# A change to a kernel

A Trainium2 kernel in Tile. Each change is traced through the code before it is run; then its result is given, and at the end why.

## The inputs

From the reference program:

~~~python
D_MODEL = 1024
BATCH = 1
SEQ = 1024
DEPTH = 1
CHUNK = 64
N_META = 16
Q_BLOCK = 128
EPS = 1e-6
NEG_INF = -1e30
ROPE_BASE = 10000.0
FOX_HEADS = 8
FOX_HEAD_DIM = D_MODEL // (2 * FOX_HEADS)
FOX_WIDTH = FOX_HEADS * FOX_HEAD_DIM
MLA_HEADS = 8
MLA_NOPE_DIM = 64
MLA_ROPE_DIM = 32
MLA_V_DIM = D_MODEL // (2 * MLA_HEADS)
MLA_Q_RANK = D_MODEL // 4
MLA_KV_RANK = D_MODEL // 8
MLA_QK_DIM = MLA_NOPE_DIM + MLA_ROPE_DIM
MLA_WIDTH = MLA_HEADS * MLA_V_DIM
D_MIX = FOX_WIDTH + MLA_WIDTH
IN_SPLITS = (FOX_WIDTH, FOX_WIDTH, FOX_WIDTH, FOX_HEADS, FOX_WIDTH,
             MLA_Q_RANK, MLA_KV_RANK, MLA_ROPE_DIM, MLA_WIDTH)
D_IN = sum(IN_SPLITS)
kernel_name = "hybrid_fox_mla_parallel_heads"
_drawn_inputs = setup_inputs
def setup_inputs(seed: int = 0) -> dict:
    key = jax.random.key(seed)
    ks = jax.random.split(key, 14)
    n = jax.random.normal
    f32 = jnp.float32
    return {
        "x": n(ks[0], (BATCH, SEQ, D_MODEL), f32),
        "meta": n(ks[1], (N_META, D_MODEL), f32),
        "norm_pre": 1.0 + 0.05 * n(ks[2], (DEPTH, D_MODEL), f32),
        "norm_post": 1.0 + 0.05 * n(ks[3], (DEPTH, D_MODEL), f32),
        "w_in": n(ks[4], (DEPTH, D_MODEL, D_IN), f32) * D_MODEL ** -0.5,
        "b_f": 2.0 + 0.5 * n(ks[5], (DEPTH, FOX_HEADS), f32),
        "q_norm": 1.0 + 0.05 * n(ks[6], (DEPTH, MLA_Q_RANK), f32),
        "w_uq": n(ks[7], (DEPTH, MLA_Q_RANK, MLA_HEADS * MLA_QK_DIM), f32) * MLA_Q_RANK ** -0.5,
        "kv_norm": 1.0 + 0.05 * n(ks[8], (DEPTH, MLA_KV_RANK), f32),
        "w_ukv": n(ks[9], (DEPTH, MLA_KV_RANK, MLA_HEADS * (MLA_NOPE_DIM + MLA_V_DIM)), f32) * MLA_KV_RANK ** -0.5,
        "w_out": n(ks[10], (DEPTH, D_MIX, D_MODEL), f32) * D_MIX ** -0.5,
    }
def setup_inputs(seed=0):
    import zlib
    import numpy as np
    out = dict(_drawn_inputs(seed))
    spreads = {}
    factors = {'q_norm': 5.054, 'kv_norm': 3.14}
    for name, (base, spread) in spreads.items():
        noise = np.random.default_rng([zlib.crc32(name.encode()), seed]).standard_normal(out[name].shape)
        drawn = base * np.exp(spread * noise) if base else spread * noise
        out[name] = __import__('jax').numpy.asarray(drawn.astype(out[name].dtype))
    for name, factor in factors.items():
        out[name] = (out[name] * factor).astype(out[name].dtype)
    return out
~~~

## The kernel

This version passes the check below.

~~~python
from collections import deque
from contextlib import ExitStack
from itertools import zip_longest
import concourse.bass as bass
import concourse.tile as tile
from concourse import mybir
from concourse._compat import with_exitstack
from concourse.masks import make_identity
F32 = mybir.dt.float32
F32R = mybir.dt.float32r
BF16 = mybir.dt.bfloat16
F16 = mybir.dt.float16
I32 = mybir.dt.int32
AF = mybir.ActivationFunctionType
ALU = mybir.AluOpType
AX = mybir.AxisListType
PSUM = bass.MemoryType.PSUM
DRAM = bass.MemoryType.DRAM
P = 128
D = 1024
S = 1024
NM = 16
L = NM + S
NC = D // P
NT = S // P
H = 8
HD = 64
EPS = 1e-6
MASKED = -(2.0**100)
PSCALE = 32768.0
CHUNKS = ((0, 346), (346, 346), (692, 348))
XA = NM + S // 2
XCHUNKS = ((0, 264), (264, 264), (XA, 512))
HALVES = ((0, 512), (512, 512))
COL_FQ, COL_FK, COL_FV, COL_F, COL_FG = 0, 512, 1024, 1536, 1544
COL_CQ, COL_CKV, COL_KR, COL_MG = 2056, 2312, 2440, 2472
@with_exitstack
def hybrid_kernel(ctx, tc, x, meta, norm_pre, norm_post, w_in, b_f, q_norm, w_uq, kv_norm, w_ukv, w_out,
                  rope_nat, rope_q, out):
    nc = tc.nc
    V, A, G, T, SY = nc.vector, nc.scalar, nc.gpsimd, nc.tensor, nc.sync
    def pool(name, bufs=1, space=None, side=None):
        kw = {}
        if space is not None:
            kw["space"] = space
        if side is not None:
            kw["side"] = side
        st = ExitStack()
        return st.enter_context(tc.tile_pool(name=name, bufs=bufs, **kw)), st
    dram, dram_st = pool("dram", space=DRAM)
    ctx.enter_context(dram_st)
    lat_d = dram.tile([2, 4, P, L], F32, name="lat_d")
    vm_d = dram.tile([NT + 1, P, H, 2, HD], F16, name="vm_d")
    og_d = dram.tile([8, P, S], F32, name="og_d")
    mg_d = dram.tile([4, P, S], F32, name="mg_d")
    cum_d = dram.tile([2, H, L], F32, name="cum_d")
    y_d = dram.tile([6, P, D], F32, name="y_d")
    const, const_st = pool("const")
    ctx.enter_context(const_st)
    ident = const.tile([P, P], F32, name="ident")
    make_identity(nc, ident)
    ident16 = const.tile([P, P], BF16, name="ident16")
    V.tensor_copy(ident16, ident)
    tri = const.tile([P, P], BF16, name="tri")
    G.memset(tri, 0.0)
    G.affine_select(tri, tri, pattern=[[-1, P]], compare_op=ALU.is_ge, fill=MASKED, base=0, channel_multiplier=1)
    blk = const.tile([P, 64], BF16, name="blk")
    G.memset(blk, 0.0)
    G.memset(blk[0:64, :], MASKED)
    zo = const.tile([P, 2], F32, name="zo")
    G.memset(zo, 0.0)
    G.memset(zo[64:65, 1:2], 1.0)
    G.memset(zo[96:97, 1:2], 1.0)
    def fill(eng, t, p0, p1, n, k):
        (A.copy if eng is A else eng.tensor_copy)(t[p0:p1, 0:n], zo[p0:p1, k : k + 1].to_broadcast([p1 - p0, n]))
    eps_t = const.tile([P, 1], F32, name="eps_t")
    V.memset(eps_t, EPS)
    tiny = const.tile([P, 1], F32, name="tiny")
    G.memset(tiny, 1e-30)
    ones16 = const.tile([P, P], BF16, name="ones16")
    G.memset(ones16, 1.0)
    inv_f = const.tile([P, 4], F32, name="inv_f")
    inv_m = const.tile([P, 4], F32, name="inv_m")
    gcol = const.tile([P, NC], F32, name="gcol")
    gq = const.tile([P, 2], F32, name="gq")
    gkv = const.tile([P, 1], F32, name="gkv")
    bf = const.tile([P, H], F32, name="bf")
    warm = const.tile([P, 1], F32, name="warm")
    A.activation(warm, eps_t, AF.Sqrt)
    V_pool, V_st = pool("vp", side="left")
    ctx.enter_context(V_st)
    Vt = V_pool.tile([P, NT + 1, H + 1, 2, HD], F16, name="Vt")
    xb_pool, xb_st = pool("xb", side="right")
    ctx.enter_context(xb_st)
    xBh = xb_pool.tile([P, NC, S // 2], F32R, name="xBh")
    xBl = xb_pool.tile([P, NC, S // 2], F32R, name="xBl")
    fw, fw_st = pool("fw", bufs=2, side="right")
    ctx.enter_context(fw_st)
    xa_pool, xat_st = pool("xat", side="right")
    xAh = xa_pool.tile([P, NC, XA], F32R, name="xAh")
    xAl = xa_pool.tile([P, NC, XA], F32R, name="xAl")
    def xT(lo, c, c0, n):
        t, o = (((xAh, xAl), 0), ((xBh, xBl), XA))[c0 >= XA]
        return t[lo][:, c, c0 - o : c0 - o + n]
    def split(raw, hi, lo, hi_eng, lo_eng):
        if hi_eng is A:
            A.copy(hi, raw)
        else:
            hi_eng.tensor_copy(hi, raw)
        lo_eng.tensor_tensor(lo, raw, hi.bitcast(F32), ALU.subtract)
    def rsqrt_mean(pl, ss, n, tag):
        sd = pl.tile([P, n], F32, name="sd", tag=f"sd{tag}", bufs=2)
        A.activation(sd, ss, AF.Sqrt, bias=eps_t)
        r0 = pl.tile([P, n], F32, name="r0", tag=f"r0{tag}", bufs=2)
        V.reciprocal(r0, sd)
        v = pl.tile([P, n], F32, name="v", tag=f"v{tag}", bufs=2)
        V.tensor_scalar(v, ss, EPS, -0.5, ALU.add, ALU.mult)
        V.tensor_tensor(v, v, r0, ALU.mult)
        V.tensor_tensor(v, v, r0, ALU.mult)
        r = pl.tile([P, n], F32, name="r", tag=f"r{tag}", bufs=2)
        V.scalar_tensor_tensor(r, v, 1.5, r0, ALU.add, ALU.mult)
        return r
    a2, a2_st = pool("a2", side="left")
    a1, a1_st = pool("a1", side="left")
    xa, xa_st = pool("xa", side="right")
    xs, xs_st = pool("xs", bufs=2, side="right")
    ps_a, ps_a_st = pool("ps_a", bufs=4, space=PSUM)
    ps_t, ps_t_st = pool("ps_t", bufs=4, space=PSUM)
    xTmh = xa.tile([P, NC, P], F32R, name="xTmh")
    xTml = xa.tile([P, NC, P], F32R, name="xTml")
    rnat = xa.tile([P, NT + 1, 64], F32, name="rnat")
    fnat = xa.tile([P, NT + 1, H], F32, name="fnat")
    W1 = 424
    w1h = a1.tile([P, NC, W1], F32R, name="w1h")
    w1l = a1.tile([P, NC, W1], F32R, name="w1l")
    w2h = a2.tile([P, NC, 512], F32R, name="w2h")
    w2l = a2.tile([P, NC, 512], F32R, name="w2l")
    wv = w_in[0].rearrange("(c p) n -> p c n", p=P)
    gB = xa.tile([P, D], F32, name="gB")
    wkv = w_ukv[0].rearrange("p (h k d) -> p k h d", k=2, d=HD)
    wv_h = xa.tile([P, H, HD], F32R, name="wv_h")
    wv_l = xa.tile([P, H, HD], F32R, name="wv_l")
    scale_f = xa.tile([P, 512], BF16, name="scale_f")
    scale_m = xa.tile([P, 512], BF16, name="scale_m")
    def load_ukv(k, hi, lo, pl, tag):
        raw = pl.tile([P, 2, H, HD], F32, name="wkr", tag=tag, bufs=2)[:, 0]
        SY.dma_start(raw, wkv[:, k], allow_slow_non_contiguous=True)
        V.tensor_scalar(raw, raw, gkv, None, ALU.mult)
        split(raw, hi, lo, A, V)
        return raw
    xts = {}
    def load_x(t):
        if t < 4:
            xt = xs.tile([P, D], F32, name=f"xt{t}", tag="xt")
        else:
            xt = fw.tile([P, D], F32, name=f"xt{t}", tag="wr", bufs=2)
        if t == 0:
            G.memset(xt[0:96, :], 0.0)
            SY.dma_start(xt[96:112, :], meta)
            SY.dma_start(xt[112:128, :], meta)
        else:
            SY.dma_start(xt, x[0, (t - 1) * P : t * P, :])
        xts[t] = xt
    raws = deque()
    def load_w(k, cols):
        pl, tag = ((fw, "wr"), (xa, "wr2"))[k % 2]
        raw = pl.tile([P, 2, 512], F32, name="wraw", tag=tag, bufs=2)
        o = 0
        for c0, n in cols:
            SY.dma_start(raw[:, :, o : o + n], wv[:, 2 * (k % 4) : 2 * (k % 4) + 2, c0 : c0 + n],
                         allow_slow_non_contiguous=True)
            o += n
        raws.append(raw)
    def load_w1(k):
        load_w(k, ((COL_CQ, 416), (COL_F, 8)))
    def load_w2(k):
        load_w(k, ((COL_FV, 512),))
    def split_w1(k):
        raw = raws.popleft()
        split(raw[:, :, 0:W1], w1h[:, 2 * k : 2 * k + 2, :], w1l[:, 2 * k : 2 * k + 2, :], A, V)
    def split_w2(k):
        raw = raws.popleft()
        split(raw, w2h[:, 2 * k : 2 * k + 2, :], w2l[:, 2 * k : 2 * k + 2, :], V, G)
        for c in range(2 * k, 2 * k + 2):
            sq = xa.tile([P, 512], BF16, name="sq", tag="sq", bufs=2)
            A.activation(sq, raw[:, c - 2 * k, :], AF.Square, scale=gcol[:, c : c + 1])
            T.matmul(wsum, ones16, sq, start=c == 0, stop=c == NC - 1)
    def xh(t, c):
        return xTmh[:, c, :] if t == 0 else xT(0, c, NM + (t - 1) * P, P)
    def xl(t, c):
        return xTml[:, c, :] if t == 0 else xT(1, c, NM + (t - 1) * P, P)
    def natural_groups(pss, wh, wl, lo, n, c0=0, c1=NC):
        for c in range(c0, c1):
            for t, ps in pss:
                o = ps[:, lo : lo + n]
                T.matmul(o, xh(t, c), wh[:, c, lo : lo + n], start=c == 0, stop=False)
                T.matmul(o, xh(t, c), wl[:, c, lo : lo + n], start=False, stop=False)
                T.matmul(o, xl(t, c), wh[:, c, lo : lo + n], start=False, stop=c == NC - 1)
    def norm(t):
        xt = xts[t]
        junk = xa.tile([P, D], BF16, name="junk", tag="vs", bufs=2)
        ss = xs.tile([P, 1], F32, name="ss", tag="ssx", bufs=2)
        A.activation(junk, xt, AF.Square, scale=D**-0.5, accum_out=ss)
        r = rsqrt_mean(xs, ss, 1, "x")
        V.scalar_tensor_tensor(xt, xt, r, gB, ALU.mult, ALU.mult)
    def turn(t):
        xt = xts.pop(t)
        for g in range(2):
            pt = ps_t.tile([P, 4, P], F32, name="pt", tag="pt")
            for k in range(4):
                c = 4 * g + k
                T.transpose(pt[:, k, :], xt[:, c * P : (c + 1) * P], ident)
            sl = slice(4 * g, 4 * g + 4)
            if t == 0:
                split(pt, xTmh[:, sl, :], xTml[:, sl, :], A, V)
                split(pt[:, :, 112:128], xAh[:, sl, 0:NM], xAl[:, sl, 0:NM], A, V)
            else:
                split(pt, xT(0, sl, NM + (t - 1) * P, P), xT(1, sl, NM + (t - 1) * P, P), A, V)
    def split_v(src, scale, hi, lo):
        vs = xa.tile([P, H, HD], F32, name="vs", tag="vs", bufs=2)
        V.tensor_tensor(vs, src.rearrange("p (h d) -> p h d", d=HD), scale.rearrange("p (h d) -> p h d", d=HD), ALU.mult)
        A.copy(hi, vs)
        G.tensor_tensor(lo, vs, hi, ALU.subtract)
    def column_scales(ss, n, scale):
        b = xa.tile([P, 512], F32, name="bound", tag="vs", bufs=2)
        A.activation(b, ss, AF.Sqrt, scale=float(n), bias=tiny)
        bits = b.bitcast(I32)
        V.tensor_scalar(bits, bits, 0x7F800000, None, ALU.bitwise_and)
        V.tensor_scalar(bits, bits, -1.0, float(268 << 23), ALU.mult, ALU.add)
        V.tensor_copy(scale, b)
    def inverse_scales(scale, inv):
        pt = ps_t.tile([P, 4], F32, name="pinv", tag="pt")
        for k in range(4):
            T.matmul(pt[:, k : k + 1], scale[:, k * P : (k + 1) * P], ident16[:, 0:1], start=True, stop=True)
        V.tensor_scalar(inv.bitcast(I32), pt.bitcast(I32), -1.0, float(254 << 23), ALU.mult, ALU.add)
    def psa(name):
        return ps_a.tile([P, 512], F32, name=name, tag="psa")
    def latents(t):
        ps = psa("ps1")
        lo = 256 if t == 0 else 0
        natural_groups([(t, ps)], w1h, w1l, lo, W1 - lo)
        latents_out(t, ps)
    def latents_out(t, ps):
        nt = xs.tile([P, 448], F32, name="nt", tag="nt", bufs=1)
        junk = xa.tile([P, D], BF16, name="junk2", tag="vs", bufs=2)
        ss = xs.tile([P, 2], F32, name="ss2", tag="ss2", bufs=2)
        if t > 0:
            A.activation(junk[:, 0:256], ps[:, 0:256], AF.Square, scale=1.0 / 16.0, accum_out=ss[:, 0:1])
        else:
            V.memset(ss[:, 0:1], 1.0)
        A.activation(junk[:, 0:128], ps[:, 256:384], AF.Square, scale=P**-0.5, accum_out=ss[:, 1:2])
        r = rsqrt_mean(xs, ss, 2, "l")
        if t > 0:
            V.tensor_scalar(nt[:, 0:256], ps[:, 0:256], r[:, 0:1], 96.0**-0.5, ALU.mult, ALU.mult)
        V.tensor_scalar(nt[:, 256:384], ps[:, 256:384], r[:, 1:2], None, ALU.mult)
        kr = xs.tile([P, 40], F32, name="kr", tag="kr", bufs=2)
        V.tensor_copy(kr, ps[:, 384:424])
        t1 = xs.tile([P, 32], F32, name="t1", tag="t1", bufs=2)
        G.tensor_tensor(t1, kr[:, 0:32], rnat[:, t, 0:32], ALU.mult)
        t2 = xs.tile([P, 32], F32, name="t2", tag="t2", bufs=2)
        G.tensor_tensor(t2[:, 0:16], kr[:, 16:32], rnat[:, t, 32:48], ALU.mult)
        G.tensor_tensor(t2[:, 16:32], kr[:, 0:16], rnat[:, t, 48:64], ALU.mult)
        G.tensor_tensor(nt[:, 384:416], t1, t2, ALU.add)
        G.tensor_tensor(nt[:, 416:448], t1, t2, ALU.add)
        G.tensor_copy(fnat[:, t, :], kr[:, 32:40])
        nts[t] = nt
    nts, lts = {}, {}
    def latents_T(t):
        nt = nts.pop(t)
        b0 = 2 if t == 0 else 0
        pt = ps_t.tile([P, 4, P], F32, name="pl", tag="pt")
        for b, c0 in ((0, 0), (1, 128), (2, 256), (3, 320)):
            if b >= b0:
                T.transpose(pt[:, b, :], nt[:, c0 : c0 + P], ident)
        lat = xs.tile([P, 2, 4, P], F32R, name="lat", tag="lat", bufs=1)
        split(pt[:, b0:, :], lat[:, 0, b0:, :], lat[:, 1, b0:, :], A, V)
        if t == 0:
            for k in range(2):
                SY.dma_start(lat_d[k, 2:4, :, 0:NM].rearrange("b p k -> p b k"), lat[:, k, 2:4, 112:128].bitcast(F32))
        else:
            SY.dma_start(lat_d[:, :, :, NM + (t - 1) * P : NM + t * P].rearrange("h b p k -> p h b k"), lat.bitcast(F32))
        lts[t] = lat[:, 0, 2, :], lat[:, 1, 2, :]
    def latents_V(t):
        lh, ll = lts.pop(t)
        pv = ps_a.tile([P, 512], F32, name="pv", tag="psa")
        T.matmul(pv, lh, wv_h.rearrange("p h d -> p (h d)"), start=True, stop=False)
        T.matmul(pv, lh, wv_l.rearrange("p h d -> p (h d)"), start=False, stop=False)
        T.matmul(pv, ll, wv_h.rearrange("p h d -> p (h d)"), start=False, stop=True)
        vm = xs.tile([P, H, 2, HD], F16, name="vm", tag="vm", bufs=1)
        split_v(pv, scale_m, vm[:, :, 0, :], vm[:, :, 1, :])
        SY.dma_start(vm_d[t], vm)
    def values_out(t, ps):
        split_v(ps, scale_f, Vt[:, t, 1 : H + 1, 0, :], Vt[:, t, 1 : H + 1, 1, :])
    def values(t):
        ps = psa("ps2")
        natural_groups([(t, ps)], w2h, w2l, 0, 512)
        values_out(t, ps)
    load_x(1)
    SY.dma_start(gB, norm_pre[0:1, :].to_broadcast([P, D]))
    load_x(2)
    for k in range(4):
        load_w1(k)
    SY.dma_start(gcol, norm_pre[0].rearrange("(c p) -> p c", p=P), allow_slow_non_contiguous=True)
    for k in range(4):
        load_w2(k)
    norm(1)
    norm(2)
    split_w1(0)
    split_w1(1)
    turn(1)
    split_w1(2)
    turn(2)
    split_w1(3)
    load_x(0)
    load_x(3)
    SY.dma_start(gkv, kv_norm[0].rearrange("(c p) -> p c", p=P), allow_slow_non_contiguous=True)
    SY.dma_start(gq, q_norm[0].rearrange("(c p) -> p c", p=P), allow_slow_non_contiguous=True)
    SY.dma_start(bf, b_f[0:1, :].to_broadcast([P, H]))
    SY.dma_start(rnat, rope_nat.rearrange("t p c -> p t c"))
    l1, l2 = psa("l1"), psa("l2")
    natural_groups([(1, l1), (2, l2)], w1h, w1l, 0, W1)
    wsum = ps_t.tile([P, 512], F32, name="wsum", tag="pt")
    split_w2(0)
    latents_out(1, l1)
    split_w2(1)
    v1, v2 = psa("v1"), psa("v2")
    vgs = [(1, v1), (2, v2)]
    natural_groups(vgs, w2h, w2l, 0, 512, 0, 2)
    latents_T(1)
    latents_out(2, l2)
    split_w2(2)
    natural_groups(vgs, w2h, w2l, 0, 512, 2, 4)
    norm(0)
    split_w2(3)
    norm(3)
    natural_groups(vgs, w2h, w2l, 0, 512, 4, 6)
    latents_T(2)
    turn(0)
    load_x(4)
    natural_groups(vgs, w2h, w2l, 0, 512, 6, 8)
    column_scales(wsum, D, scale_f)
    values_out(1, v1)
    values_out(2, v2)
    wvr = load_ukv(1, wv_h, wv_l, fw, "wr")
    usq = xa.tile([P, 512], BF16, name="usq", tag="sq", bufs=2)
    A.activation(usq, wvr.rearrange("p h d -> p (h d)"), AF.Square)
    latents(0)
    usum = ps_t.tile([P, 512], F32, name="usum", tag="pt")
    T.matmul(usum, ones16, usq, start=True, stop=True)
    column_scales(usum, P, scale_m)
    turn(3)
    latents_V(1)
    latents_V(2)
    inverse_scales(scale_f, inv_f)
    inverse_scales(scale_m, inv_m)
    order = [1, 2, 0] + list(range(3, NT + 1))
    load_x(5)
    for k in range(3, NT + 1):
        t = order[k]
        if k + 1 <= NT:
            norm(t + 1)
        latents(t)
        if k + 3 <= NT:
            load_x(t + 3)
        latents_T(order[k - 1])
        values(order[k - 1])
        if k + 1 <= NT:
            turn(t + 1)
        latents_V(order[k - 1])
    latents_T(NT)
    values(NT)
    latents_V(NT)
    FN = [P, NT + 1, H]
    z = xa.tile(FN, F32, name="z")
    V.tensor_tensor(z, fnat, bf.unsqueeze(1).to_broadcast(FN), ALU.add)
    na = xa.tile(FN, F32, name="na")
    V.scalar_tensor_tensor(na, z, -1.0, z, ALU.mult, ALU.min)
    ee = xa.tile(FN, F32, name="ee")
    A.activation(ee, na, AF.Exp)
    uu = xa.tile(FN, F32, name="uu")
    V.tensor_scalar(uu, ee, 1.0, None, ALU.add)
    lu = xa.tile(FN, F32, name="lu")
    A.activation(lu, uu, AF.Ln)
    V.scalar_tensor_tensor(ee, uu, 1.0, ee, ALU.subtract, ALU.subtract)
    V.reciprocal(uu, uu)
    V.tensor_tensor(ee, ee, uu, ALU.mult)
    V.tensor_tensor(lu, lu, ee, ALU.subtract)
    V.scalar_tensor_tensor(lu, z, 0.0, lu, ALU.min, ALU.subtract)
    A.activation(warm, lu[:, 0, 0:1], AF.Exp)
    a1_st.close()
    pad, pad_st = pool("pad", side="left")
    pad.tile([P, 8 * L - NC * D + 64], F32, name="pad")
    cu, cu_st = pool("cu", side="left")
    zt = cu.tile([H, L], F32, name="zt")
    for g in range(3):
        pf = ps_t.tile([P, 4, P], F32, name="pf", tag="pt")
        tt = [t for t in range(4 * g, 4 * g + 4) if t <= NT]
        for k, t in enumerate(tt):
            T.transpose(pf[0:H, k, :], lu[:, t, :], ident)
        if g == 0:
            A.copy(zt[:, 0:NM], pf[0:H, 0, 112:128])
        k0 = 1 if g == 0 else 0
        n = len(tt) - k0
        c0 = NM + (tt[k0] - 1) * P
        A.copy(zt[:, c0 : c0 + n * P], pf[0:H, k0 : k0 + n, :])
    ncum = cu.tile([H, L], F32, name="ncum")
    ones = cu.tile([H, L], F32, name="ones")
    G.memset(ones, 1.0)
    V.tensor_tensor_scan(ncum, ones, zt, 0.0, ALU.mult, ALU.subtract)
    chi = cu.tile([H, L], F32R, name="chi")
    clo = cu.tile([H, L], F32R, name="clo")
    split(ncum, chi, clo, V, V)
    for k, src in enumerate((chi, clo)):
        SY.dma_start(cum_d[k], src.bitcast(F32))
    ps_t_st.close()
    ps_a_st.close()
    xs_st.close()
    xa_st.close()
    cu_st.close()
    pad_st.close()
    a2_st.close()
    stp, stp_st = pool("stp", side="left")
    ctx.enter_context(stp_st)
    at, at_st = pool("at", side="left")
    ctx.enter_context(at_st)
    ps_g, ps_g_st = pool("ps_g", bufs=2, space=PSUM)
    ps_s, ps_s_st = pool("ps_s", bufs=2, space=PSUM)
    ps_1, ps_1_st = pool("ps_1", bufs=1, space=PSUM)
    ps_o, ps_o_st = pool("ps_o", bufs=1, space=PSUM)
    for st in (ps_g_st, ps_s_st, ps_1_st, ps_o_st):
        ctx.enter_context(st)
    NBLK = 2 * (NT + 1) + 2
    STEPS = ((7, 0), (6, 1), (5, 2), (4, 3))
    ST = [[stp.tile([P, L], F32R, name=f"st{b}{k}") for k in range(4)] for b in range(2)]
    jobs = deque()
    agenda = {}
    now = [0]
    evacs = deque()
    credit = [0.0]
    def later(n, fn):
        agenda.setdefault(now[0] + n, []).append(fn)
    class Operands:
        def __init__(self, kind, load, parts, first=0):
            self.kind, self.load, self.parts, self.first, self.loaded = kind, load, parts, first, None
    def add_job(head, cost, gen, operands=None):
        jobs.append((head, cost, gen, operands))
    def prepare():
        seen = {}
        for j in list(jobs)[:10]:
            o = j[3]
            if o is None:
                continue
            s = seen.setdefault(o.kind, [])
            if o not in s:
                s.append(o)
            k = s.index(o)
            if k < 3 - (o.kind == "q") and o.loaded is None and now[0] >= o.first:
                o.load()
                o.loaded = now[0]
            if k < 2 and o.loaded is not None and o.parts and (now[0] > o.loaded or j is jobs[0]):
                o.parts()
                o.parts = None
    def work(head, amount):
        credit[0] += amount
        prepare()
        while jobs and jobs[0][0] <= head and credit[0] > 0.0:
            prepare()
            c = next(jobs[0][2], None)
            if c is None:
                jobs.popleft()
                prepare()
            else:
                credit[0] -= c
    def evacuate():
        while evacs:
            evacs.popleft()()
    def evacuate_later(fn):
        evacuate()
        evacs.append(fn)
    avs = ps_o.tile([P, 2, 2, HD], F32, name="avs")
    LAG = 3
    NPH = 3
    phs = [at.tile([P, NBLK * P], F16, name=f"ph{k}", tag=f"ph{k}", bufs=1) for k in range(NPH)]
    for ph in phs:
        G.memset(ph, 0.0)
    def scores(i, passes, mask, mask_w, s1):
        W = NM + P * (i + 1)
        s3 = None
        if i < 3:
            sf = s1
            pieces = [(sf[:, 112 : 112 + W], 0, W)]
        else:
            s2 = ps_s.tile([P, 2, 512], F32, name="s2", tag="s2")
            sf = s2.rearrange("p a b -> p (a b)")
            pieces = [(s2[:, 0, 112:512], 0, 400), (s2[:, 1, 0 : min(512, W - 400)], 400, min(512, W - 400))]
        if i == NT - 1:
            s3 = s1[:, 384:512]
            pieces.append((s3, 912, P))
        for pi, (o, k0, w) in enumerate(pieces):
            last = pi == len(pieces) - 1
            for q, (sta, mov) in enumerate(passes):
                T.matmul(o, sta[:, i * P : (i + 1) * P], mov[:, k0 : k0 + w],
                         start=q == 0, stop=q == len(passes) - 1 and not last)
            if last:
                T.matmul(o[:, w - mask_w : w], ident16, mask, start=False, stop=True)
        return sf, s3
    def peaks(i, sf, s3):
        W = NM + P * (i + 1)
        nb = at.tile([P, 2], F32, name="nb", tag="nb", bufs=4)
        if s3 is None:
            V.tensor_reduce(nb[:, 0:1], sf[:, 112 : 112 + W], AX.X, ALU.max, negate=True)
        else:
            V.tensor_reduce(nb[:, 0:1], sf[:, 112:1024], AX.X, ALU.max, negate=True)
            V.tensor_reduce(nb[:, 1:2], s3, AX.X, ALU.max, negate=True)
            V.tensor_tensor(nb[:, 0:1], nb[:, 0:1], nb[:, 1:2], ALU.min)
        return nb
    def exponentials(i, sf, s3, nb, pr, sums):
        W = NM + P * (i + 1)
        if s3 is None:
            A.activation(pr, sf[:, 112 : 112 + W], AF.Exp, bias=nb[:, 0:1], accum_out=sums[:, i : i + 1])
        else:
            A.activation(pr[:, 0:912], sf[:, 112:1024], AF.Exp, bias=nb[:, 0:1], accum_out=sums[:, i : i + 1])
            A.activation(pr[:, 912:L], s3, AF.Exp, bias=nb[:, 0:1], accum_out=sums[:, NT : NT + 1])
    def high(i, pr, ph):
        W = NM + P * (i + 1)
        A.activation(ph[:, 112 : 112 + W], pr, AF.Copy, scale=PSCALE)
    def low(i, pr, ph):
        n = i + 1
        W = NM + P * n
        V.scalar_tensor_tensor(ph[:, P + P * n : P + 2 * P * n], pr[:, NM:W], PSCALE, ph[:, P : P + P * n],
                               ALU.mult, ALU.subtract)
        V.scalar_tensor_tensor(ph[:, 96:112], pr[:, 0:NM], PSCALE, ph[:, 112:128], ALU.mult, ALU.subtract)
    def weighted(av, i, pT, vh):
        n = i + 1
        avf = av.rearrange("p t d -> p (t d)")
        for j in range(n + 1):
            p0 = 96 if j == 0 else 0
            T.matmul(avf, pT[p0:P, j, :], Vt[p0:P, j, vh].rearrange("p t d -> p (t d)"), start=j == 0, stop=False)
        for j in range(1, n + 1):
            T.matmul(avf[:, 0:HD], pT[:, n + j, :], Vt[:, j, vh, 0], start=False, stop=j == n)
    def head_end(onat, hh, sums):
        V.tensor_tensor(sums[:, NT - 1 : NT], sums[:, NT - 1 : NT], sums[:, NT : NT + 1], ALU.add)
        rs = at.tile([P, NT], F32, name="rs", tag="rs", bufs=2)
        V.reciprocal(rs, sums[:, 0:NT])
        V.tensor_scalar(rs, rs, 0.5 / PSCALE, None, ALU.mult)
        o = onat[:, :, hh * HD : (hh + 1) * HD]
        G.tensor_tensor(o, o, rs.unsqueeze(2).to_broadcast([P, NT, HD]), ALU.mult)
    extras = {}
    gates = {}
    def pair_end(onat, inv, pr_i, dst=None):
        def half(z):
            ps = ps_g.tile([P, 512], F32, name="pso", tag="g")
            for k in range(4):
                T.transpose(ps[:, k * P : (k + 1) * P], onat[:, 4 * z + k, :], ident)
            og = at.tile([P, 512], F32, name="og", tag="og", bufs=2)
            V.scalar_tensor_tensor(og, ps, inv, gates[pr_i, z], ALU.mult, ALU.mult)
            if dst is None:
                SY.dma_start(og_d[pr_i][:, z * 512 : (z + 1) * 512], og)
            else:
                split(og, dst[0][:, z * 512 : (z + 1) * 512], dst[1][:, z * 512 : (z + 1) * 512], A, V)
        for z in range(2):
            extras[now[0] + 1 + z] = lambda z=z: half(z)
    def extra():
        fn = extras.pop(now[0], None)
        if fn is not None:
            fn()
    steps = {}
    def step(first):
        now[0] += 1
        n = now[0]
        if first is not None:
            (ia, ib), passes, mask, mask_w, sums = first[0:5]
            s1 = ps_1.tile([P, 512], F32, name="s1", tag="s1") if ib < 3 else None
            sc = [scores(i, passes, mask, mask_w, s1) for i in (ia, ib)]
            nbs = [peaks(i, *x) for i, x in zip((ia, ib), sc)]
            wa, wb = NM + P * (ia + 1), NM + P * (ib + 1)
            pr = at.tile([P, wa + wb], F32, name="pr", tag="pr", bufs=2)
            prs = pr[:, 0:wa], pr[:, wa : wa + wb]
            for i, x, nb, p in zip((ia, ib), sc, nbs, prs):
                exponentials(i, *x, nb, p, sums)
            b0 = (1 + 2 * (ia + 1)) * P
            ph = phs[n % NPH]
            steps[n] = dict(t=(ia, ib), pr=prs, ph=ph, phs=(ph, ph[:, b0:]), b0=b0 // P, rest=first[5:])
        evacuate()
        prev = steps.get(n - 1)
        if prev is not None:
            for i, p, h in zip(prev["t"], prev["pr"], prev["phs"]):
                low(i, p, h)
            prev["pT"] = at.tile([P, NBLK, P], F16, name="pT", tag="pT", bufs=3)
            SY.dma_start_transpose(prev["pT"], prev["ph"])
        if first is not None:
            for i, p, h in zip((ia, ib), prs, steps[n]["phs"]):
                high(i, p, h)
        for fn in agenda.pop(n, ()):
            fn()
        old = steps.pop(n - LAG, None)
        if old is not None:
            (ia, ib), o, pT = old["t"], old["b0"], old["pT"]
            vh, onat, hh, after = old["rest"]
            weighted(avs[:, 1], ia, pT[:, 0:o, :], vh)
            weighted(avs[:, 0], ib, pT[:, o:, :], vh)
            V.tensor_reduce(onat[:, ib : ia + 1 : ia - ib, hh * HD : (hh + 1) * HD], avs.rearrange("p i t d -> p i d t"),
                            AX.X, ALU.add)
            if after is not None:
                after()
    def run_head(head, vh, hh, passes, mask, mask_w, onat, after):
        sums = at.tile([P, NT + 1], F32, name="sums", tag="sums", bufs=2)
        def end():
            head_end(onat, hh, sums)
            if after is not None:
                after()
        total = sum(j[1] for j in jobs if j[0] == head)
        for k, tiles in enumerate(STEPS):
            step((tiles, passes, mask, mask_w, sums, vh, onat, hh, end if k == len(STEPS) - 1 else None))
            work(head, 0.6 * total / len(STEPS))
            extra()
            work(head, 0.4 * total / len(STEPS))
        credit[0] = 1e9
        work(head, 0.0)
        credit[0] = 0.0
        evacuate()
        assert not jobs or jobs[0][0] > head
    wvw = w_in[0].rearrange("(c p) n -> p c n", p=P)
    def load_w(segs, w):
        def load():
            raw = fw.tile([P, NC, P], F32, name="wr", tag="wr", bufs=2)
            o = 0
            for c0, n in segs:
                SY.dma_start(raw[:, :, o : o + n], wvw[:, :, c0 : c0 + n], allow_slow_non_contiguous=True)
                o += n
            w.append(raw)
        def parts():
            hi = fw.tile([P, NC, P], F32R, name="wh", tag="wh")
            lo = fw.tile([P, NC, P], F32R, name="wl", tag="wl")
            split(w[0], hi, lo, A, G)
            w[:] = hi, lo
        return Operands("w", load, parts)
    def chan_group(ps, w, c0, n):
        hi, lo = w
        for c in range(NC):
            T.matmul(ps[:, 0:n], hi[:, c, :], xT(0, c, c0, n), start=c == 0, stop=False)
            T.matmul(ps[:, 0:n], hi[:, c, :], xT(1, c, c0, n), start=False, stop=False)
            T.matmul(ps[:, 0:n], lo[:, c, :], xT(0, c, c0, n), start=False, stop=c == NC - 1)
            if c in (1, 3, 5):
                yield n / 400.0
    lp, lp_st = pool("lp", side="left")
    ck = [lp.tile([P, L], F32R, name=f"ck{k}") for k in range(2)]
    rq_t = lp.tile([P, S], F32, name="rq_t")
    wk_h = lp.tile([P, H, HD], F32R, name="wk_h")
    wk_l = lp.tile([P, H, HD], F32R, name="wk_l")
    def load_latent(dst, k, b, p0=0):
        SY.dma_start(dst.bitcast(F32), lat_d[k, b, p0:P, L - dst.shape[1] :])
    for b in range(2):
        QS, KS, Q2, K2 = ST[b]
        fill((A, V)[b], Q2, 64, 128, L, 1)
        fill((A, V)[b], K2, 64, 128, L, 0)
    def fox_proj(h):
        QS, KS, Q2, K2 = ST[h % 2]
        w = []
        def gen():
            for k in range(2):
                SY.dma_start(K2[64 + 32 * k : 65 + 32 * k, :].bitcast(F32), cum_d[k][h : h + 1, :])
            for c0, n in XCHUNKS:
                ps = ps_g.tile([P, 512], F32, name="psq", tag="g")
                yield from chan_group(ps, w, c0, n)
                q0 = max(c0, NM)
                qs = slice(q0 - NM, c0 + n - NM)
                pq = ps[0:64, q0 - c0 : n]
                pk = ps[64:128, 0:n]
                ks = slice(c0, c0 + n)
                A.activation(QS[0:64, qs], pq, AF.Copy, scale=0.125)
                A.activation(Q2[0:64, qs], pq, AF.Copy, scale=0.125)
                A.copy(KS[0:64, ks], pk)
                A.copy(KS[64:128, ks], pk)
                def evac(pq=pq, pk=pk, qs=qs, ks=ks):
                    V.scalar_tensor_tensor(QS[64:128, qs], pq, 0.125, QS[0:64, qs].bitcast(F32), ALU.mult, ALU.subtract)
                    V.tensor_tensor(K2[0:64, ks], pk, KS[0:64, ks].bitcast(F32), ALU.subtract)
                evacuate_later(evac)
                yield n / 400.0
        return 10.4, gen(), load_w(((COL_FQ + h * HD, HD), (COL_FK + h * HD, HD)), w)
    onat = None
    def gate_job(kind, p4, zs):
        w = []
        prep = load_w((((COL_FG, COL_MG)[kind == "m"] + p4 * P, P),), w)
        def gen():
            for z in zs:
                ps = ps_g.tile([P, 512], F32, name="psg", tag="g")
                yield from chan_group(ps, w, NM + 512 * z, 512)
                e = at.tile([P, 512], F32, name="ge", tag="ge", bufs=1)
                A.activation(e, ps, AF.Tanh, scale=0.5)
                if kind == "f":
                    def evac(e=e, ps=ps, z=z):
                        gates[p4, z] = g = at.tile([P, 512], F32, name="gate", tag="gate", bufs=3)
                        V.scalar_tensor_tensor(g, e, 1.0, ps, ALU.add, ALU.mult)
                else:
                    def evac(e=e, ps=ps, z=z):
                        V.scalar_tensor_tensor(e, e, 1.0, ps, ALU.add, ALU.mult)
                        SY.dma_start(mg_d[p4][:, 512 * z : 512 * z + 512], e)
                evacuate_later(evac)
                yield 1.3
        return 5.15 * len(zs), gen(), prep
    GATES = ((("f", 0, (0, 1)),), (("m", 0, (0,)), ("m", 1, (0,))), (("f", 1, (0, 1)),), (("m", 2, (0,)), ("m", 3, (0,))),
             (("f", 2, (0, 1)),), (("m", 0, (1,)),), (("f", 3, (0, 1)),))
    def fox_jobs(h):
        add_job(h, *fox_proj(h + 1))
        for g in GATES[h]:
            add_job(h, *gate_job(*g))
    add_job(-1, *fox_proj(0))
    fox_jobs(0)
    work(-1, 3.0)
    now[0] += 1
    work(-1, 1e9)
    credit[0] = 0.0
    evacuate()
    def mla_k(pair):
        def gen(c0, n):
            ps = ps_g.tile([P, 512], F32, name="psk", tag="g")
            hi = wk_h[:, 2 * pair : 2 * pair + 2, :].rearrange("p h d -> p (h d)")
            lo = wk_l[:, 2 * pair : 2 * pair + 2, :].rearrange("p h d -> p (h d)")
            T.matmul(ps[:, 0:n], hi, ck[0][:, c0 : c0 + n], start=True, stop=False)
            T.matmul(ps[:, 0:n], hi, ck[1][:, c0 : c0 + n], start=False, stop=False)
            T.matmul(ps[:, 0:n], lo, ck[0][:, c0 : c0 + n], start=False, stop=True)
            dst = [[t[0:64, c0 : c0 + n] for t in KS3[KSET[2 * pair + b]]] for b in range(2)]
            for b in range(2):
                A.copy(dst[b][0], ps[64 * b : 64 * b + 64, 0:n])
            def evac():
                for b in range(2):
                    V.tensor_tensor(dst[b][1], ps[64 * b : 64 * b + 64, 0:n], dst[b][0].bitcast(F32), ALU.subtract)
            evacuate_later(evac)
            yield 0.8
        return [(0.8, gen(c0, n), None) for c0, n in CHUNKS]
    wkr = []
    def load_wk():
        wkr.append(at.tile([P, 512], F32, name="wkr", tag="og", bufs=2).rearrange("p (h d) -> p h d", d=HD))
        SY.dma_start(wkr[0], wkv[:, 0], allow_slow_non_contiguous=True)
        SY.dma_start(rq_t, rope_q)
    def split_wk():
        V.tensor_scalar(wkr[0], wkr[0], gkv, None, ALU.mult)
        split(wkr[0], wk_h, wk_l, A, V)
    with tc.manual_schedule(engines={mybir.EngineType.PE}):
        for h in range(H - 1):
            pr_i, hh = divmod(h, 2)
            if h == H - 3:
                for k in range(2):
                    later(1 + k, lambda k=k: load_latent(ck[k], k, 2))
                later(3, load_wk)
                later(4, split_wk)
            if hh == 0:
                onat = at.tile([P, NT, P], F32, name="onat", tag="onat", bufs=2)
            if h < H - 2:
                fox_jobs(h + 1)
            else:
                add_job(H - 1, *gate_job("m", 1, (1,)))
                k0 = mla_k(0)
                add_job(H - 1, *k0[0])
            QS, KS, Q2, K2 = ST[h % 2]
            run_head(h, h + 1, hh, ((QS, KS), (Q2, K2)), tri, P, onat,
                     (lambda o=onat, p=pr_i: pair_end(o, inv_f[:, p : p + 1], p)) if hh else None)
        xat_st.close()
        mp, mp_st = pool("mp", side="right")
        cqh = mp.tile([P, 2, S], F32R, name="cqh")
        cql = mp.tile([P, 2, S], F32R, name="cql")
        KS3 = [(ST[0][2], ST[0][3]), (mp.tile([P, L], F32R, name="kh2"), mp.tile([P, L], F32R, name="kl2")),
               (ST[1][2], ST[1][3])]
        KSET = (0, 1, 2, 0, 1, 2, 1, 0)
        def load_values(t0, t1):
            for t in range(t0, t1):
                SY.dma_start(Vt[:, t, 0:H], vm_d[t])
        wqv = w_uq[0].rearrange("(c p) (h e) -> p c h e", p=P, e=96)
        def mla_q(h):
            QH, QL = ST[h % 2][0:2]
            w = []
            def load():
                raw = mp.tile([P, 2, P], F32, name="wqr", tag="wqr", bufs=1)
                SY.dma_start(raw[:, :, 0:96], wqv[:, :, h, :], allow_slow_non_contiguous=True)
                SY.dma_start(raw[:, :, 96:112], wqv[:, :, h, 80:96], allow_slow_non_contiguous=True)
                SY.dma_start(raw[:, :, 112:128], wqv[:, :, h, 64:80], allow_slow_non_contiguous=True)
                w.append(raw)
            def parts():
                raw = w[0]
                hi = mp.tile([P, 2, P], F32R, name="wqh", tag="wqh", bufs=2)
                lo = mp.tile([P, 2, P], F32R, name="wql", tag="wql", bufs=2)
                for c in range(2):
                    G.tensor_scalar(raw[:, c, :], raw[:, c, :], gq[:, c : c + 1], None, ALU.mult)
                split(raw, hi, lo, G, G)
                w[:] = hi, lo
            def gen(c0, n):
                hi, lo = w
                ps = ps_g.tile([P, 512], F32, name="psq", tag="g")
                for c in range(2):
                    T.matmul(ps, hi[:, c, :], cqh[:, c, c0 : c0 + n], start=c == 0, stop=False)
                    T.matmul(ps, hi[:, c, :], cql[:, c, c0 : c0 + n], start=False, stop=False)
                    T.matmul(ps, lo[:, c, :], cqh[:, c, c0 : c0 + n], start=False, stop=c == 1)
                def evac():
                    qt = mp.tile([P, 512], F32, name="qt", tag="qt", bufs=1)
                    V.tensor_tensor(qt, ps, rq_t[:, c0 : c0 + n], ALU.mult)
                    split(qt, QH[:, c0 : c0 + n], QL[:, c0 : c0 + n], A, G)
                evacuate_later(evac)
                yield 1.3
            o = Operands("q", load, parts)
            return [(1.3, gen(c0, n), o) for c0, n in HALVES]
        wo_v = w_out[0].rearrange("(c p) n -> p c n", p=P)
        def load_wo(c, hl):
            raw = fw.tile([P, 2, 512], F32, name="wor", tag="wr", bufs=2)
            SY.dma_start(raw, wo_v[:, c, :].rearrange("p (z n) -> p z n", z=2))
            def fn():
                hi, lo = (t[:, 2 * (c % 4) : 2 * (c % 4) + 2, :] for t in hl)
                split(raw, hi, lo, A, G)
                for z in range(2):
                    wos[c, z] = hi[:, z, :], lo[:, z, :]
            later(1, fn)
        def load_og(t, c0, n, first=0):
            ogs[t] = {}
            def load():
                raw = fw.tile([P, NC, P], F32, name="ogr", tag="wr", bufs=2)
                SY.dma_start(raw[:, 0:n, :], og_d[c0 : c0 + n, :, t * P : (t + 1) * P].rearrange("c p k -> p c k"))
                ogs[t]["raw"] = raw
            def parts():
                raw = ogs[t]["raw"]
                hi = fw.tile([P, NC, P], F32R, name="ogh", tag="wh", bufs=2)
                lo = fw.tile([P, NC, P], F32R, name="ogl", tag="wl", bufs=2)
                split(raw[:, 0:n, :], hi[:, 0:n, :], lo[:, 0:n, :], A, G)
                ogs[t].update({c0 + c: (hi[:, c, :], lo[:, c, :]) for c in range(n)})
            return Operands("w", load, parts, first)
        def out_group(ps, og, z, c0, c1, first, last):
            for c in range(c0, c1):
                (hi, lo), (wh, wl) = og[c], wos[c, z]
                T.matmul(ps, hi, wh, start=c == first, stop=False)
                T.matmul(ps, hi, wl, start=False, stop=False)
                T.matmul(ps, lo, wh, start=False, stop=c == last)
        wos = {}
        oo = {}
        ogs = {}
        late = {}
        NE = 4
        def early_out(t, z):
            def gen():
                ps = ps_g.tile([P, 512], F32, name="psy", tag="g")
                out_group(ps, ogs[t], z, 0, NE, 0, NE - 1)
                if t >= 6:
                    if z == 0:
                        late[t] = fin.tile([P, D], F32, name=f"late{t}")
                    A.copy(late[t][:, z * 512 : (z + 1) * 512], ps)
                else:
                    ys = at.tile([P, 512], F32, name="ys", tag="ys", bufs=1)
                    A.copy(ys, ps)
                    SY.dma_start(y_d[t][:, z * 512 : (z + 1) * 512], ys)
                yield 2.56
            if z == 0:
                oo[t] = load_og(t, 0, NE, 4 * H + 7)
            return 2.56, gen(), oo[t]
        def load_rope(s):
            for k in range(2):
                load_latent(KS3[s][k][64:P, :], k, 3, 64)
        def load_cq(c):
            for k in range(2):
                load_latent((cqh, cql)[k][:, c, :], k, c)
        for c in range(2):
            later(1, lambda c=c: load_cq(c))
        for s in range(2):
            later(2 + s, lambda s=s: load_rope(s))
        for k in range(3):
            later(4 + k, lambda k=k: load_values(3 * k, 3 * k + 3))
        q0, q1 = mla_q(0), mla_q(1)
        for j in (q0[0], k0[1], q0[1], k0[2], gate_job("m", 2, (1,))):
            add_job(H - 1, *j)
        for j in (gate_job("m", 3, (1,)), *q1):
            add_job(H, *j)
        QS, KS, Q2, K2 = ST[1]
        run_head(H - 1, H, 1, ((QS, KS), (Q2, K2)), tri, P, onat, lambda o=onat: pair_end(o, inv_f[:, 3:4], 3))
        load_rope(2)
        ojobs = deque((t, z) for t in range(NT) for z in range(2))
        NJOBS = (0, 1, 2, 2, 2, 2, 3, 4)
        og7 = ST[0][0], ST[0][1]
        for h in range(H):
            p4, hh = divmod(h, 2)
            if hh == 0:
                onat = at.tile([P, NT, P], F32, name="onatm", tag="onat", bufs=2)
            else:
                def load_gate(p4=p4):
                    for z in range(2):
                        gates[4 + p4, z] = g = at.tile([P, 512], F32, name="gatem", tag="gate", bufs=3)
                        SY.dma_start(g, mg_d[p4][:, z * 512 : (z + 1) * 512])
                later(3, load_gate)
            if h == 0:
                for c in range(4):
                    later(3 + c, lambda c=c: load_wo(c, (xBh, xBl)))
            if h == H - 1:
                lp_st.close()
                mp_st.close()
                fin, fin_st = pool("fin", side="right")
                ctx.enter_context(fin_st)
                wo2 = fin.tile([P, NC, 512], F32R, name="wo2h"), fin.tile([P, NC, 512], F32R, name="wo2l")
                for c in range(4, 8):
                    later(c // 2 - 1, lambda c=c: load_wo(c, wo2))
            g = h + 1
            if g < H:
                qs = mla_q(g + 1) if g < H - 1 else []
                ks = mla_k(g // 2 + 1) if g % 2 == 1 and g < H - 1 else []
                os = [early_out(*ojobs.popleft()) for _ in range(NJOBS[g])]
                if g == 1:
                    js = [qs[0], ks[0], qs[1], ks[1], ks[2]] + os
                else:
                    js = [j for group in zip_longest(qs, ks, os) for j in group if j is not None]
                for j in js:
                    add_job(H + g, *j)
            QH, QL = ST[h % 2][0:2]
            KH, KL = KS3[KSET[h]]
            last = (lambda o=onat, p=4 + p4: pair_end(o, inv_m[:, p - 4 : p - 3], p, og7 if p == 7 else None)) if hh else None
            run_head(H + h, h, hh, ((QH, KH), (QL, KH), (QH, KL)), blk, 64, onat, last)
    tl, tl_st = pool("tl", side="left")
    ctx.enter_context(tl_st)
    gpost = fin.tile([P, D], F32, name="gpost")
    SY.dma_start(gpost, norm_post[0:1, :].to_broadcast([P, D]))
    rows = {}
    slots = deque([(tl, "row", 1), (at, "onat", 2)] + [(at, "pr", 2)] * 2 + [(at, f"ph{k}", 1) for k in range(NPH)]
                  + [(at, "pT", 3)] * 3 + [(at, "onat", 2), (tl, "row", 1)] + [(at, "pr", 2)] * 2)
    def row(name):
        pl, tag, bufs = slots.popleft()
        w = {"row": D, "onat": D, "pr": 2 * NM + 9 * P}.get(tag, NBLK * P // 2)
        return pl.tile([P, w], F32, name=name, tag=tag, bufs=bufs)[:, 0:D]
    def load_rows(t):
        if t < 6:
            y1 = row("y1")
            SY.dma_start(y1, y_d[t])
        else:
            y1 = late[t]
        xr = row("xr")
        SY.dma_start(xr, x[0, t * P : (t + 1) * P, :])
        rows[t] = y1, xr
    def load_late(t):
        o = load_og(t, NE, 7 - NE)
        o.load()
        o.parts()
        ogs[t][7] = og7[0][:, t * P : (t + 1) * P], og7[1][:, t * P : (t + 1) * P]
        if t == order[-1]:
            pss[t] = [ps_g.tile([P, 512], F32, name="psf", tag="g") for _ in range(2)]
        else:
            ps = ps_s.tile([P, 2, 512], F32, name="psf", tag="s2")
            pss[t] = ps[:, 0, :], ps[:, 1, :], ps.rearrange("p a b -> p (a b)")
    def products(t, c0, c1):
        for z in range(2):
            out_group(pss[t][z], ogs[t], z, max(c0, NE), c1, NE, 7)
    def final(t, last):
        y1, xr = rows.pop(t)
        nh = 2 if last else 1
        w = D // nh
        ss = tl.tile([P, 2], F32, name="ssm", tag="ssm", bufs=2)
        for k in range(nh):
            sl = slice(k * w, (k + 1) * w)
            V.tensor_tensor(y1[:, sl], pss[t][k if last else 2], y1[:, sl], ALU.add)
            junk = at.tile([P, D], BF16, name="junkm", tag="ge", bufs=1)
            A.activation(junk[:, sl], y1[:, sl], AF.Square, scale=D**-0.5, accum_out=ss[:, k : k + 1])
        if nh == 2:
            V.tensor_tensor(ss[:, 0:1], ss[:, 0:1], ss[:, 1:2], ALU.add)
        r = rsqrt_mean(tl, ss[:, 0:1], 1, "y")
        for k in range(nh):
            sl = slice(k * w, (k + 1) * w)
            V.scalar_tensor_tensor(y1[:, sl], y1[:, sl], r, gpost[:, sl], ALU.mult, ALU.mult)
            (V if last else G).tensor_tensor(y1[:, sl], y1[:, sl], xr[:, sl], ALU.add)
            SY.dma_start(out[0, t * P : (t + 1) * P, sl], y1[:, sl])
    A.activation(warm, eps_t, AF.Sqrt)
    pss = {}
    order = (0, 1, 6, 7, 2, 3, 4, 5)
    for t in order[:2]:
        load_late(t)
    for t in order[:5]:
        load_rows(t)
    step(None)
    products(order[0], 0, 7)
    step(None)
    products(order[1], 0, 7)
    step(None)
    for _ in range(2):
        step(None)
        extra()
    for k, t in enumerate(order):
        products(t, 7 if k < 2 else 0, 8)
        final(t, t == order[-1])
        if k + 2 < NT:
            load_late(order[k + 2])
        if k + 5 < NT:
            load_rows(order[k + 5])
_INS = ['x', 'meta', 'norm_pre', 'norm_post', 'w_in', 'b_f', 'q_norm', 'w_uq', 'kv_norm', 'w_ukv', 'w_out']
def _rope_tables():
    import numpy as np
    pos = np.arange(L, dtype=np.float32)
    inv = (10000.0 ** (-np.arange(0, 32, 2, dtype=np.float64) / 32.0)).astype(np.float32)
    ang = (pos[:, None] * inv[None, :]).astype(np.float64)
    c, s = np.cos(ang).astype(np.float32), np.sin(ang).astype(np.float32)
    nat = np.concatenate([c, c, -s, s], axis=1)
    first = np.zeros((P, 64), np.float32)
    first[96:112] = nat[:NM]
    first[112:128] = nat[:NM]
    nat = np.concatenate([first[None], nat[NM:].reshape(NT, P, 64)], axis=0)
    ct, st = c[NM:].T, s[NM:].T
    q = np.concatenate([np.ones((64, S), np.float32), ct, ct, -st, st], axis=0)
    return np.ascontiguousarray(nat), np.ascontiguousarray(q)
def kernel(**inputs):
    import numpy as _np
    import concourse.bacc as _bacc
    from concourse.bass_utils import run_bass_kernel_spmd as _run
    nc = _bacc.Bacc("TRN2", target_bir_lowering=False, num_devices=1, dynamic_dma_scratch_size=512)
    arrays, args = {}, []
    nat, q = _rope_tables()
    for name, a in [(n, inputs[n]) for n in _INS] + [("rope_nat", nat), ("rope_q", q)]:
        a = _np.ascontiguousarray(a)
        arrays[f"in_{name}"] = a
        args.append(nc.dram_tensor(f"in_{name}", a.shape, mybir.dt.from_np(a.dtype), kind="ExternalInput").ap())
    o = nc.dram_tensor("out_0", (1, S, D), F32, kind="ExternalOutput").ap()
    with tile.TileContext(nc) as tc:
        hybrid_kernel(tc, *args, o)
    r = _run(nc, [arrays], core_ids=[0])
    return r.results[0]["out_0"]
~~~

## The check

Each version is built for the chip and then run in the instruction-level simulator with its race detector on. The run must end, and the outputs must be finite and agree with the reference within bounds. A version can fail by a data race, a semaphore race, a deadlock, NaN or inf, wrong values, a read of memory that it has not written, or a refusal by the build. The simulator fills memory that was never written with NaN and refuses most reads of bytes that still belong to an earlier tile. Tile gives a tile its slot at its first write; tiles of one tag take their slots in the order in which the code first writes them, while other ready work may be reordered; a deadlock over slots is found when the kernel is built.

## Change 1, to the kernel above

~~~diff
--- before.py
+++ after.py
@@ -737,7 +737,7 @@
     def split_wk():
         V.tensor_scalar(wkr[0], wkr[0], gkv, None, ALU.mult)
         split(wkr[0], wk_h, wk_l, A, V)
-    with tc.manual_schedule(engines={mybir.EngineType.PE}):
+    with tc.manual_schedule(engines={mybir.EngineType.PE, mybir.EngineType.Activation, mybir.EngineType.DVE}):
         for h in range(H - 1):
             pr_i, hh = divmod(h, 2)
             if h == H - 3:
~~~

### Trace

1. The diff has one hunk. `tc.manual_schedule(engines={mybir.EngineType.PE})` gains `Activation` and `DVE`. No tile, tag, bank, shape or operand changes. The block runs from the first `run_head` loop through the last MLA `run_head`, so ScalarE and VectorE instructions there are now fixed in written order, as PE's already were. The definition of `manual_schedule` is not printed; its name and use are read as "written order on the named engines".

2. Fixed written order by itself adds no data cycle, since each read follows its write in the text. The danger is slots: a tile's first write waits for the release of an older tile of the tag, and that release waits for all of the older tile's accessors. If one of those accessors is written later on a queue that is already blocked by that wait, itself or through another engine, a cycle forms. The small tags come next.

3. `pr`, bufs 2: `exponentials` writes it in step n, and `low` reads it in step n+1. Step n+2's write follows that `low` in the text, so two slots suffice. `s2`, bufs 2: step (4,3) takes two, and both are read by `exponentials` before the next step's scores. `s1` has one slot, one tile per step, read in the same step. `pT`, bufs 3: step n+1 writes pT(n), and `weighted` reads it in step n+3, after `pT(n+2)` is created in the same step. That makes three live at once, which fits.

4. `ps_g`, tag "g", bufs 2. Users inside the fox part are `psq`, `psg` and `pso`. `evacuate_later(evac)` first runs the previous evac and then queues the new one. So group k's VectorE read is written only when group k+1 finishes or when the next `step` calls `evacuate()`. Between generators, that allows group k (evac pending) and group k+1 (accumulating): two tiles, exactly the slots. Can `half` come in as a third at that moment?

5. Placement of `half`: head 1's last step is n. Its `after` runs at n+3 (LAG = 3), so `extras` gets keys n+4 and n+5. Head 2 owns steps n+1..n+4. Hence half(0) of pair 0 runs at head 2, k=3, and half(1) runs at head 3, k=0, each between `work(head, 0.6 * total / 4)` and the 0.4 part.

6. Head 2, k=3: total = 10.4 + 10.3 = 20.7. The fox chunks cost 4x0.66, 4x0.66 and 4x1.28, ending at 2.64, 5.28 and 10.40; gate z0 ends at 15.54. The credit sum after k=2 is 15.525, so z0 has finished, and `evacuate()` in step k=3 writes its evac. Up to 18.63, z1 advances to 19.38, partial. Live: one `psg` plus `pso`, two slots. This one fits.

7. Head 3, k=0: the credit was reset to 0. The jobs are fox_proj(4) at 10.4 and two gates at 5.15 each, total 20.7. The first share is 0.6*20.7/4 = 3.105. Chunk 0 consumes 2.64; its evac is queued and not written. Credit 0.465 > 0, so chunk 1 allocates `psq` and issues c=0,1, reaching 3.30, and work stops. Then `extra()` calls half(1): `pso` is a third live tile of tag "g".

8. Follow the queues there. PE: the chunk 1 matmuls (c=0,1), the `pso` transposes, then chunk 1's c=2... . The transposes need a slot. Chunk 1's own slot cannot free, because its remaining matmuls sit behind them on PE. Chunk 0's slot frees only after its evac, `V.scalar_tensor_tensor(QS[64:128, qs], pq, ...)` and `V.tensor_tensor(K2[0:64, ks], pk, ...)`.

9. VectorE text order: half(1)'s `V.scalar_tensor_tensor(og, ps, inv, gates[pr_i, z], ...)` comes first; chunk 0's evac is written only in the following `work` (0.4 share), when chunk 1 reaches its `evacuate_later`. Before the change VectorE was free, so the ready evac could go ahead of og. Now og waits for the transposes, the transposes wait for the slot, the slot waits for the evac, and the evac waits behind og. Does another line call `evacuate()` in between? None: `extra` does not, and `work` returned before chunk 1 ended. The cycle closes.

10. ScalarE in order: chunk 0's copies are written before the half, so they add nothing to this cycle. aside, values are unchanged, and the Tile notion of dependencies still covers races.

11. Weighing: the slot cycle at head 3, step k=0 follows from fixed trace arithmetic, not from timing, and slot deadlocks are found at build. Forecast: deadlock over the two `ps_g` slots. The remaining doubt is the exact meaning of `manual_schedule`.

Verdict before the run: it deadlocks (chance of passing: 6 in 100).

### Result

The version deadlocked.

~~~text
DeadlockException: Deadlock detected!
Tile xr_6955 (needed by I-6956, InstDMACopy from kernel.py::929) is waiting for a slot of tag 'ph0' of pool 'at' (bufs=1); all of that tag's slots are held by ph0_1504.
Tile xr_6957 (needed by I-6958, InstDMACopy from kernel.py::929) is waiting for a slot of tag 'ph1' of pool 'at' (bufs=1); all of that tag's slots are held by ph1_1505.
Tile pso_2762 (needed by I-2763, InstMatmult from kernel.py::554) is waiting for a slot of tag 'g' of pool 'ps_g' (bufs=2); all of that tag's slots are held by psq_2726, psq_2755.
Tile wr_3012 (needed by I-3013, InstDMACopy from kernel.py::629) is waiting for a slot of tag 'wr' (without tag= or offset=, a tile's tag is its name) of pool 'fw' (bufs=2); all of that tag's slots are held by wr_2668, wr_2928.
If the tiles on a line above must be live at the same time, raise bufs= for their tag or give some of them another tag.
  line 1011, in kernel: with tile.TileContext(nc) as tc:
~~~

## Trying a fix

Steps 7 to 9 found it: `pso_2762` is `half`'s tile, and `psq_2726` and `psq_2755` are chunks 0 and 1. The pending evacuation must be written before `half` takes its slot; `half` is the one place covering every call through `extra()`.

~~~diff
--- before.py
+++ after.py
@@ -550,4 +550,5 @@
     def pair_end(onat, inv, pr_i, dst=None):
         def half(z):
+            evacuate()
             ps = ps_g.tile([P, 512], F32, name="pso", tag="g")
             for k in range(4):
~~~

Chunk 0's VectorE reads now precede `og`, so only chunk 1 and `pso` hold tag `g`. The risk is an evacuation that takes a fourth `gate` tile before `og` frees one; at k=3 of heads 2, 4 and 6 gate z1 stops at 19.38 of 20.7, so none is pending. The `wr` and `ph` lines look like consequences. A second cycle hidden in ScalarE or VectorE order remains possible, though the tags of step 3 recount within their slots. Chance of passing: 83 in 100.

The patched version passed the check.

The run confirms that the ordered version builds and agrees with the reference; it was not run on a chip. It does not test the recount of the other tags separately. The patch cures the fault and keeps all three engines in the set. It gives up only the freedom to write `og` before a pending evacuation. The cause's "the one place covering every call" is false: `extra()`, just before `fn()`, covers every `half` too.

## Why change 1 failed

The rule that decides the case is that a tile needs a free slot at its first write, and on an engine held to written order a release cannot overtake an earlier instruction that waits, itself or through another engine, for that slot. The slot part is stated in the check; the order part is the reading of `manual_schedule` that the runs support. Before the change VectorE was outside the set, so a ready `evac` could go first.

On a chip. The build stops while the instructions are being ordered, so no program exists and nothing reaches a chip.

The trace in hindsight. The forecast was right. Steps 7 to 9 decided it, and their counts (3.105, 2.64, 3.30) hold. Step 4's "Users inside the fox part are `psq`, `psg` and `pso`" is false: the first job of `mla_k(0)`, queued in the loop's last head, makes a `psk` when it runs in Fox head `H - 1`. Its "written only when group k+1 finishes or when the next `step` calls `evacuate()`" is false as well, since `run_head` also calls it at its end. Step 3's "one tile per step" for `s1` is false: steps (4,3) make none, because `ib < 3` fails. None of these touches the cycle. The reading of `manual_schedule` in step 1 was a guess, and the deadlock and the pass of the patched version support it.

To carry over. When an engine is added to a written-order set, check each tag, in PSUM or SBUF, for readers whose emission is deferred, and count the tiles live wherever other code can take a slot before the deferred read is written.
